# A change to a kernel

A Trainium2 kernel in Tile. Each change is traced through the code before it is run; then its result is given, and at the end why.

## The inputs

From the reference program:

~~~python
D_MODEL = 1024
BATCH = 1
SEQ = 256
DEPTH = 1
D_MIX = D_MODEL
N_MIXERS = 4
GROUP_W = D_MIX // N_MIXERS
CONF_KERNEL = 31
CONF_GROUPS = 4
GN_EPS = 1e-5
SCONV_KERNEL = 3
ATT_HEADS = 4
HEAD_DIM = GROUP_W // ATT_HEADS
MOBA_BLOCK = 256
MOBA_TOP_K = 3
Q_BLOCK = 128
LRU_BLOCKS = 4
LRU_BLOCK_W = GROUP_W // LRU_BLOCKS
LRU_CONV = 4
LRU_C = 8.0
D_FF = 4 * D_MODEL
RMS_EPS = 1e-6
CONF_COLS = 2 * GROUP_W
SC_COLS = 3 * GROUP_W
ATT_COLS = 3 * GROUP_W
LRU_COLS = 2 * GROUP_W
IN_COLS = CONF_COLS + SC_COLS + ATT_COLS + LRU_COLS
kernel_name = "hybrid_parallel_groups_moba_rglru_conv"
_drawn_inputs = setup_inputs
def setup_inputs(seed: int = 0) -> dict:
    key = jax.random.key(seed)
    ks = jax.random.split(key, 24)
    f32 = jnp.float32
    def nrm(k, shape, scale):
        return jax.random.normal(k, shape, f32) * scale
    def gain(k, shape):
        return 1.0 + 0.05 * jax.random.normal(k, shape, f32)
    u = jax.random.uniform(ks[20], (DEPTH, GROUP_W), f32, 0.9, 0.999)
    base = u ** (1.0 / LRU_C)
    lru_lam = jnp.log(base) - jnp.log1p(-base)
    return {
        "x": jax.random.normal(ks[0], (BATCH, SEQ, D_MODEL), f32),
        "pre_mix_g": gain(ks[1], (DEPTH, D_MODEL)),
        "w_in": nrm(ks[2], (DEPTH, D_MODEL, IN_COLS), D_MODEL ** -0.5),
        "conf_dw_w": nrm(ks[3], (DEPTH, CONF_KERNEL, GROUP_W), CONF_KERNEL ** -0.5),
        "conf_dw_b": nrm(ks[4], (DEPTH, GROUP_W), 0.02),
        "conf_gn_g": gain(ks[5], (DEPTH, GROUP_W)),
        "conf_gn_b": nrm(ks[6], (DEPTH, GROUP_W), 0.02),
        "sconv_w": nrm(ks[7], (DEPTH, SCONV_KERNEL, GROUP_W), SCONV_KERNEL ** -0.5),
        "lru_conv_w": nrm(ks[8], (DEPTH, LRU_CONV, GROUP_W), LRU_CONV ** -0.5),
        "lru_conv_b": nrm(ks[9], (DEPTH, GROUP_W), 0.02),
        "lru_wa": nrm(ks[10], (DEPTH, LRU_BLOCKS, LRU_BLOCK_W, LRU_BLOCK_W), LRU_BLOCK_W ** -0.5),
        "lru_ba": nrm(ks[11], (DEPTH, GROUP_W), 0.02),
        "lru_wx": nrm(ks[12], (DEPTH, LRU_BLOCKS, LRU_BLOCK_W, LRU_BLOCK_W), LRU_BLOCK_W ** -0.5),
        "lru_bx": nrm(ks[13], (DEPTH, GROUP_W), 0.02),
        "lru_lam": lru_lam,
        "w_out": nrm(ks[14], (DEPTH, D_MIX, D_MODEL), D_MIX ** -0.5),
        "post_mix_g": gain(ks[15], (DEPTH, D_MODEL)),
        "pre_mlp_g": gain(ks[16], (DEPTH, D_MODEL)),
        "mlp_w1": nrm(ks[17], (DEPTH, D_MODEL, D_FF), D_MODEL ** -0.5),
        "mlp_w2": nrm(ks[18], (DEPTH, D_FF, D_MODEL), D_FF ** -0.5),
        "post_mlp_g": gain(ks[19], (DEPTH, D_MODEL)),
    }
def setup_inputs(seed=0):
    import zlib
    import numpy as np
    out = dict(_drawn_inputs(seed))
    spreads = {}
    factors = {'conf_dw_b': 3.614, 'conf_gn_b': 7.267, 'lru_ba': 59.076, 'lru_bx': 35.296}
    for name, (base, spread) in spreads.items():
        noise = np.random.default_rng([zlib.crc32(name.encode()), seed]).standard_normal(out[name].shape)
        drawn = base * np.exp(spread * noise) if base else spread * noise
        out[name] = __import__('jax').numpy.asarray(drawn.astype(out[name].dtype))
    for name, factor in factors.items():
        out[name] = (out[name] * factor).astype(out[name].dtype)
    return out
~~~

## The kernel

This version passes the check below.

~~~python
from collections import deque
from contextlib import ExitStack
import concourse.bass as bass
import concourse.tile as tile
from concourse import mybir
from concourse.masks import make_identity
from concourse._compat import with_exitstack
F32 = mybir.dt.float32
F32R = mybir.dt.float32r
BF16 = mybir.dt.bfloat16
AF = mybir.ActivationFunctionType
ALU = mybir.AluOpType
AX = mybir.AxisListType
PSUM = bass.MemoryType.PSUM
P = 128
S = 256
D = 1024
KT = D // P
NW = 2048
WARM = 12
RMS_EPS = 1e-6
GN_EPS = 1e-5
CK, SK, LK = 31, 3, 4
HEADS = 4
HD = 64
SLOPES = [2.0 ** (-8.0 * (h + 1) / HEADS) for h in range(HEADS)]
C_CW, C_CB, C_GG, C_GB, C_SW = 0, 31, 32, 33, 34
C_LW, C_LB, C_BA, C_BX, C_LAM = 37, 41, 42, 43, 44
NPAR = 45
C_PRE = 2 * NPAR
C_MLP = C_PRE + KT
PCOLS = C_MLP + KT
HEAD = (("x0", "w0"), ("x1", "w1"), ("x2", "x3", "w2"), ("x4", "x5", "w3"), ("x6", "x7", "w4"), ("w5", "w6"), ("w7",))
HOFF = {b: PCOLS + i * S for i, b in enumerate(sum(HEAD, ()))}
HCOLS = PCOLS + 2 * KT * S
class InOrder:
    def __init__(self, tc, engine):
        self.tc, self.engine = tc, engine
    def __getattr__(self, name):
        f = getattr(self.engine, name)
        def issue(*args, **kwargs):
            ins = f(*args, **kwargs)
            return self.tc.keep_in_program_order(ins)
        return issue
@with_exitstack
def hybrid_layer(ctx, tc, x, head, win, wout, w1, w2, gates, rows, out):
    nc = tc.nc
    V, A, G, T, Q = (InOrder(tc, e) for e in (nc.vector, nc.scalar, nc.gpsimd, nc.tensor, nc.sync))
    cst = ctx.enter_context(tc.tile_pool(name="cst", bufs=1))
    wts = ctx.enter_context(tc.tile_pool(name="wts", bufs=4))
    big = ctx.enter_context(tc.tile_pool(name="big", bufs=1))
    few = ctx.enter_context(tc.tile_pool(name="few", bufs=2))
    wk_ctx = tc.tile_pool(name="wk", bufs=1)
    wk = wk_ctx.__enter__()
    pacc = ctx.enter_context(tc.tile_pool(name="pacc", bufs=1, space=PSUM))
    pmm = ctx.enter_context(tc.tile_pool(name="pmm", bufs=2, space=PSUM))
    psm = ctx.enter_context(tc.tile_pool(name="psm", bufs=2, space=PSUM))
    def sm(name):
        return psm.tile([P, 512], F32, tag="sm", name=name)
    def mm(name):
        return pmm.tile([P, 512], F32, tag="mm", name=name)
    seq = [("in", c) for c in (0, 1, 8, 5, 6, 7, 9, 3, 4, 2)]
    seq += [("out", c) for c in (3, 2, 1, 0)]
    seq += [("w1", 0)]
    for c in range(1, 16):
        seq += [("w1", c), ("w2", c - 1)]
    seq += [("w2", 15)]
    src = {"in": win, "out": wout, "w1": w1, "w2": w2}
    raw, hi, lo = {}, {}, {}
    def new_raw(n):
        k = seq[n]
        raw[k] = wts.tile([P, NW], F32, tag="raw", name=f"raw_{k[0]}{k[1]}")
        return raw[k], src[k[0]][k[1]]
    def load(n, parts=1):
        if n < len(seq):
            w, d = new_raw(n)
            for i in range(parts):
                c = slice(i * NW // parts, (i + 1) * NW // parts)
                Q.dma_start(w[:, c], d[:, c])
    def part(i, parts):
        return slice(i * NW // parts, (i + 1) * NW // parts)
    def split_hi(n, i=0, parts=1):
        if n < len(seq):
            k = seq[n]
            if i == 0:
                hi[k] = wts.tile([P, NW], F32R, tag="hi", name=f"hi_{k[0]}{k[1]}")
            c = part(i, parts)
            A.activation(hi[k][:, c], raw[k][:, c], AF.Copy)
    def split_lo(n, i=0, parts=1):
        if n < len(seq):
            k = seq[n]
            if i == 0:
                lo[k] = wts.tile([P, NW], F32R, tag="lo", name=f"lo_{k[0]}{k[1]}", bufs=3)
            c = part(i, parts)
            V.tensor_tensor(lo[k][:, c], raw[k][:, c], hi[k][:, c].bitcast(F32), op=ALU.subtract)
    def split(n, parts=1):
        for i in range(parts):
            split_hi(n, i, parts)
            split_lo(n, i, parts)
    prm = cst.tile([P, PCOLS], F32, name="prm")
    hd = big.tile([P, HCOLS], F32, tag="yy", name="hd")
    xs = [cst.tile([P, D], F32, name=f"x{t}") for t in range(2)]
    gw = wk.tile([P, 4, P], F32, name="gw")
    c = 0
    for blocks in HEAD:
        n = HOFF[blocks[-1]] + S
        Q.dma_start(hd[:, c:n], head[:, c:n])
        c = n
    def hb(b):
        return hd[:, HOFF[b]:HOFF[b] + S]
    def xpair(k):
        a, b = HOFF[f"x{k}"], HOFF[f"x{k + 1}"] - HOFF[f"x{k}"]
        return hd[:, a:a + 2 * b].rearrange("p (k c) -> p k c", c=b)[:, :, :S]
    load(1, 2)
    load(2, 2)
    load(3)
    warm = cst.tile([P, 256], BF16, name="warm")
    G.memset(warm, 0.0)
    pw = mm("warm")
    for _ in range(WARM):
        T.matmul(pw[:, :256], warm[:, :P], warm, start=True, stop=True)
    def pc(t, c, n=1):
        return prm[:, t * NPAR + c:t * NPAR + c + n]
    eps_r = cst.tile([P, 1], F32, name="eps_r")
    G.memset(eps_r, RMS_EPS)
    eps_g = cst.tile([P, 1], F32, name="eps_g")
    G.memset(eps_g, GN_EPS)
    ones = cst.tile([P, 1], F32, name="ones")
    G.memset(ones, 1.0)
    ident = cst.tile([P, P], F32, name="ident")
    G.memset(ident, 1.0)
    G.affine_select(out=ident, in_=ident, pattern=[[-1, P]], compare_op=ALU.is_equal, fill=0.0, base=0,
                    channel_multiplier=1)
    hF = wts.tile([P, KT, S], F32, tag="hi", name="hF")
    hT = big.tile([P, KT, S], F32R, tag="hT", name="hT")
    hL = big.tile([P, KT, S], F32R, tag="hL", name="hL")
    sq = [wk.tile([P, 2, 2, S], F32, name="sq", tag=t) for t in ("sqx", "pTs")]
    sq = [q[:, i] for q in sq for i in range(2)]
    def bank(b, name):
        return mm(name) if b < 0 else pacc.tile([P, 512], F32, tag=f"acc{b}", name=name)
    pu0 = [bank(b, f"pu0_{j}") for j, b in enumerate((-1, 0))]
    def native(k):
        for j in range(2):
            T.matmul(pu0[j][:, :S], hb(f"w{k}")[:, j * P:(j + 1) * P], hF[:, k, :], start=(k == 0), stop=(k == KT - 1))
    lam = hd[:, C_LAM:C_LAM + NPAR + 1:NPAR]
    spn = cst.tile([P, 2], F32, name="spn")
    spp = cst.tile([P, 2], F32, name="spp")
    nl = wk.tile([P, 2], F32, name="nl")
    ab = wk.tile([P, 2], F32, name="ab")
    e = wk.tile([P, 2], F32, name="e")
    sr = wk.tile([P, 2], F32, name="sr")
    s2 = wk.tile([P, 2], F32, name="s2")
    q = wk.tile([P, 2], F32, name="q_")
    A.preload_act_table(AF.Exp)
    def hf(k):
        V.tensor_scalar(hF[:, k, :], hb(f"x{k}"), hd[:, C_PRE + k:C_PRE + k + 1], None, op0=ALU.mult)
    def square(k):
        A.activation(sq[k // 2], xpair(k), AF.Square)
    def add(a, b):
        V.tensor_tensor(a, a, b, op=ALU.add)
    def h_hi(k):
        A.activation(hT[:, k:k + 2, :], hF[:, k:k + 2, :], AF.Copy)
    def h_lo(k):
        V.tensor_tensor(hL[:, k:k + 2, :], hF[:, k:k + 2, :], hT[:, k:k + 2, :].bitcast(F32), op=ALU.subtract)
    hf(0)
    hf(1)
    V.tensor_scalar(nl, lam, -1.0, None, op0=ALU.mult)
    square(0)
    h_hi(0)
    hf(2)
    V.tensor_tensor(ab, nl, lam, op=ALU.max)
    A.activation(e, ab, AF.Exp, scale=-1.0)
    G.tensor_copy(prm, hd[:, :PCOLS])
    hf(3)
    square(2)
    hf(4)
    add(sq[0], sq[1])
    square(4)
    h_hi(2)
    hf(5)
    add(sq[0], sq[2])
    square(6)
    A.preload_act_table(AF.Sqrt)
    hf(6)
    hf(7)
    add(sq[0], sq[3])
    V.tensor_scalar(sr, e, 2.0, None, op0=ALU.add)
    add(sq[0][:, 0], sq[0][:, 1])
    V.reciprocal(sr, sr)
    h_hi(4)
    h_hi(6)
    h_lo(0)
    h_lo(2)
    for k in range(5):
        native(k)
    R1 = cst.tile([P, S], F32, name="R1")
    R2 = cst.tile([P, S], F32, name="R2")
    rstd = cst.tile([P, 2], F32, name="rstd")
    pss = sm("pss")
    for t in range(2):
        T.matmul(pss[:, t:t + 1], sq[0][:, 0, t * P:(t + 1) * P], ones, start=True, stop=True)
    A.activation(rstd, pss[:, 0:2], AF.Sqrt, bias=eps_r, scale=1.0 / D)
    V.reciprocal(rstd, rstd)
    h_lo(4)
    native(5)
    pr = sm("pR")
    for t in range(2):
        T.transpose(pr[:, t * P:(t + 1) * P], rstd[:, t:t + 1].to_broadcast([P, P]), ident)
    native(6)
    native(7)
    G.tensor_tensor(sr, sr, e, op=ALU.mult)
    G.tensor_tensor(s2, sr, sr, op=ALU.mult)
    G.tensor_scalar(q, s2, 1.0 / 19, 1.0 / 17, op0=ALU.mult, op1=ALU.add)
    for n in (15, 13, 11, 9, 7, 5, 3, 1):
        G.tensor_tensor(q, q, s2, op=ALU.mult)
        G.tensor_scalar(q, q, 1.0 / n, None, op0=ALU.add)
    G.tensor_tensor(q, q, sr, op=ALU.mult)
    G.tensor_scalar(q, q, 2.0, None, op0=ALU.mult)
    G.tensor_scalar(nl, nl, 0.0, None, op0=ALU.max)
    G.tensor_tensor(q, q, nl, op=ALU.add)
    G.tensor_scalar(spn, q, -8.0, None, op0=ALU.mult)
    G.tensor_scalar(spp, q, 4.0, None, op0=ALU.mult)
    zpad = wk.tile([P, 2, CK - 1 + S], F32, name="zpad")
    G.memset(zpad[:, :, :CK - 1], 0.0)
    xpad = wk.tile([P, 2, LK - 1 + S], F32, name="xpad")
    G.memset(xpad[:, :, :LK - 1], 0.0)
    cpad = wk.tile([P, 2, SK - 1 + S], F32, name="cpad")
    G.memset(cpad[:, :, :SK - 1], 0.0)
    identb = cst.tile([P, P], BF16, name="identb")
    G.tensor_copy(identb, ident)
    bones = cst.tile([P, P], F32, name="bones")
    G.memset(bones, 0.0)
    G.memset(bones[0:64, 0:64], 1.0 / 64)
    G.memset(bones[64:128, 64:128], 1.0 / 64)
    bone2 = cst.tile([P, 2], F32, name="bone2")
    G.memset(bone2, 0.0)
    G.memset(bone2[0:64, 0:1], 1.0 / 64)
    G.memset(bone2[64:128, 1:2], 1.0 / 64)
    dist = wk.tile([P, S], F32, name="dist")
    G.iota(dist, pattern=[[1, S]], base=-P, channel_multiplier=-1, allow_small_or_imprecise_dtypes=True)
    G.affine_select(out=dist, in_=dist, pattern=[[-1, S]], compare_op=ALU.is_ge, fill=-1e30, base=P,
                    channel_multiplier=1)
    alibi = wk.tile([P, HEADS, S], BF16, name="alibi")
    vaug = wk.tile([P, 2, HEADS, HD + 1], F32, name="vaug")
    G.memset(vaug[:, :, :, HD:HD + 1], 1.0)
    yy = big.tile([P, 2, KT, S], F32R, tag="yy", name="yy")
    yT, yL = yy[:, 0], yy[:, 1]
    st = {}
    def f3(name, bufs=1, tag=None):
        return wk.tile([P, 2, S], F32, name=name, tag=tag or name, bufs=bufs)
    def y_hi_(k, yf):
        A.activation(yT[:, k:k + 2, :], yf, AF.Copy)
    def y_lo_(k, yf):
        V.tensor_tensor(yL[:, k:k + 2, :], yf, yT[:, k:k + 2, :].bitcast(F32), op=ALU.subtract)
    def two(pu):
        return pu.rearrange("p (j t) -> p j t", j=2)
    def proj(n, between=None):
        c = seq[n][1]
        pu = mm(f"pu{c}")
        H, L = hi["in", c], lo["in", c]
        for j in range(2):
            if j and between:
                between()
            o = pu[:, j * S:(j + 1) * S]
            for k in range(KT):
                ws = slice(j * 1024 + k * P, j * 1024 + (k + 1) * P)
                T.matmul(o, H[:, ws], hT[:, k, :], start=(k == 0), stop=False)
                T.matmul(o, H[:, ws], hL[:, k, :], start=False, stop=False)
                T.matmul(o, L[:, ws], hT[:, k, :], start=False, stop=(k == KT - 1))
        return two(pu)
    def proj_v(n):
        c = seq[n][1]
        pu = mm(f"pu{c}")
        H = hi["in", c].rearrange("p (j k n) -> p k j n", j=2, k=KT)
        L = lo["in", c].rearrange("p (j k n) -> p k j n", j=2, k=KT)
        for t in range(2):
            o = pu[:, t * S:(t + 1) * S]
            for k in range(KT):
                a, b = hT[:, k, t * P:(t + 1) * P], hL[:, k, t * P:(t + 1) * P]
                T.matmul(o, a, H[:, k], start=(k == 0), stop=False)
                T.matmul(o, a, L[:, k], start=False, stop=False)
                T.matmul(o, b, H[:, k], start=False, stop=(k == KT - 1))
        return two(pu)
    cacc = f3("cacc")
    taps = [deque((j, t) for j in range(1, CK)) for t in range(2)]
    def tap(j, t):
        V.scalar_tensor_tensor(cacc[:, t, :], zpad[:, t, j:j + S], pc(t, C_CW + j), cacc[:, t, :],
                               op0=ALU.mult, op1=ALU.add)
    def run_taps(n, t=None):
        c = t if t is not None else int(len(taps[1]) > len(taps[0]))
        for _ in range(n):
            c = c if taps[c] else 1 - c
            if taps[c]:
                tap(*taps[c].popleft())
            c = c if t is not None else 1 - c
    def conf_gate(t):
        g = st["cg", t] = wk.tile([P, S], F32, name="cg", tag="la")
        V.tensor_tensor(g, pu[t][0], R1, op=ALU.mult)
        s = st["sig", t] = wk.tile([P, S], F32, name="sig", tag="lt")
        A.activation(s, g, AF.Sigmoid)
    def conf_val(t):
        g = st["cg", t]
        V.tensor_tensor(g, pu[t][1], R1, op=ALU.mult)
        V.tensor_tensor(zpad[:, t, CK - 1:], g, st["sig", t], op=ALU.mult)
        A.activation(cacc[:, t, :], zpad[:, t, 0:S], AF.Identity, scale=pc(t, C_CW), bias=pc(t, C_CB))
    def gn_mean():
        pm = sm("pm")
        for t in range(2):
            T.matmul(pm[:, t * S:(t + 1) * S], bones, cacc[:, t, :], start=True, stop=True)
        zc = st["zc"] = f3("zc", tag="xc")
        V.tensor_tensor(zc, cacc, two(pm), op=ALU.subtract)
        st["zsq"] = f3("zsq", tag="rg")
        A.activation(st["zsq"], zc, AF.Square)
    def gn_var():
        pv = sm("pvar")
        for t in range(2):
            for i in range(2):
                c = (2 * t + i) * 2
                T.matmul(pv[:, c:c + 2], st["zsq"][:, t, i * P:(i + 1) * P], bone2, start=True, stop=True)
        rs = st["rs"] = wk.tile([P, 8], F32, name="rs")
        A.activation(rs, pv[:, 0:8], AF.Sqrt, bias=eps_g)
        V.reciprocal(rs, rs)
        rx = st["rx"] = f3("rx", tag="ig").rearrange("p j t -> p (j t)")
        A.activation(rx.rearrange("p (c n) -> p c n", n=64), rs.unsqueeze(2).to_broadcast([P, 8, 64]), AF.Copy)
        A.preload_act_table(AF.Silu)
    def gn_out():
        pr = sm("prs")
        for c in range(4):
            T.transpose(pr[:, c * P:(c + 1) * P], st["rx"][:, c * P:(c + 1) * P], ident)
        zc = st["zc"]
        y = st["cy"] = f3("yf", bufs=2)
        for t in range(2):
            V.tensor_tensor(zc[:, t, :], zc[:, t, :], pr[:, t * S:(t + 1) * S], op=ALU.mult)
            for o in (yT, y):
                A.activation(o[:, t, :], zc[:, t, :], AF.Silu, scale=pc(t, C_GG), bias=pc(t, C_GB))
        A.preload_act_table(AF.Sqrt)
    def gn_lo():
        y = st["cy"]
        for t in range(2):
            split_lo(13, t, 2)
            V.tensor_tensor(yL[:, t, :], y[:, t, :], yT[:, t, :].bitcast(F32), op=ALU.subtract)
    def scaled(o, pu, r=None):
        V.tensor_tensor(o, pu, (R1 if r is None else r)[:, None, :].to_broadcast([P, 2, S]), op=ALU.mult)
    def lru_conv(pu):
        scaled(xpad[:, :, LK - 1:], pu)
        xc = st["xc"] = f3("xc")
        for t in range(2):
            A.activation(xc[:, t, :], xpad[:, t, 0:S], AF.Identity, scale=pc(t, C_LW), bias=pc(t, C_LB))
    def lru_taps():
        xc = st["xc"]
        for j in range(1, LK):
            for t in range(2):
                V.scalar_tensor_tensor(xc[:, t, :], xpad[:, t, j:j + S], pc(t, C_LW + j), xc[:, t, :],
                                       op0=ALU.mult, op1=ALU.add)
    def lru_gates():
        xc = st["xc"]
        for w, nm, cb in ((0, "rg", C_BA), (1, "ig", C_BX)):
            pg = sm("pg")
            for t in range(2):
                T.matmul(pg[:, t * S:(t + 1) * S], gw[:, 2 * w + t, :], xc[:, t, :], start=True, stop=True)
            g = st[nm] = f3(nm)
            for t in range(2):
                A.activation(g[:, t, :], pg[:, t * S:(t + 1) * S], AF.Sigmoid, bias=pc(t, cb))
    def lru_exp():
        a, th = f3("la"), f3("lt")
        for t in range(2):
            A.activation(a[:, t, :], st["rg"][:, t, :], AF.Exp, scale=spn[:, t:t + 1])
            A.activation(th[:, t, :], st["rg"][:, t, :], AF.Tanh, scale=spp[:, t:t + 1])
        st["la"], st["lt"] = a, th
    def lru_scan():
        a, th, b = st["la"], st["lt"], st["ig"]
        V.scalar_tensor_tensor(th, a, 1.0, th, op0=ALU.add, op1=ALU.mult)
        run_taps(1)
        V.tensor_tensor(b, b, th, op=ALU.mult)
        run_taps(1)
        h = f3("lh", tag="rg")
        for t in range(2):
            V.tensor_tensor_scan(h[:, t, :], a[:, t, :], b[:, t, :], 0.0, op0=ALU.mult, op1=ALU.add)
        run_taps(1)
        st["ly"] = f3("yf", bufs=2)
        V.tensor_tensor(st["ly"], h, st["ge"], op=ALU.mult)
    def evac(name, pu, tag=None, r=None):
        st[name] = f3(name, tag=tag)
        scaled(st[name], pu, r)
    def att_v(pu):
        for t in range(2):
            A.activation(vaug[:, t, :, 0:HD], pu[:, t, :].rearrange("p (h d) -> p h d", h=HEADS), AF.Copy,
                         scale=rstd[:, t:t + 1])
    def att_scores():
        q, k = st["q"], st["k"]
        st["p"] = wk.tile([P, HEADS, 3 * P], F32, name="prob", tag="sqx")
        st["ps"] = []
        for i in range(2):
            n = (i + 1) * P
            ps = [sm("psc") if i == 0 else pacc.tile([P, 512], F32, tag=f"acc{o}", name="psc1") for o in range(2)]
            ps = [x_[:, :2 * n].rearrange("p (h s) -> p h s", s=n) for x_ in ps]
            for j in range(2):
                for o in range(2):
                    rows_ = slice(o * HD, (o + 1) * HD)
                    T.matmul(ps[o][:, j, :], q[rows_, j, i * P:(i + 1) * P], k[rows_, j, 0:n],
                             start=True, stop=False)
                for o in range(2):
                    T.matmul(ps[o][:, j, :], identb, alibi[:, 2 * j + o, S - n:S], start=False, stop=True)
            st["ps"].append(ps)
    def att_softmax():
        p = st["p"]
        mx = wk.tile([P, 8], F32, name="mx")
        mn = wk.tile([P, 8], F32, name="mn")
        for i in range(2):
            ps = st["ps"][i]
            for o in range(2):
                V.tensor_reduce(mx[:, 4 * i + 2 * o:4 * i + 2 * o + 2], ps[o], axis=AX.X, op=ALU.max)
            run_taps(1)
            V.tensor_scalar(mn[:, 4 * i:4 * i + 4], mx[:, 4 * i:4 * i + 4], -0.125, None, op0=ALU.mult)
            for o in range(2):
                for j in range(2):
                    c = 4 * i + 2 * o + j
                    A.activation(p[:, 2 * j + o, (P if i else 0):(3 * P if i else P)], ps[o][:, j, :], AF.Exp,
                                 scale=0.125, bias=mn[:, c:c + 1])
    def att_ptrans():
        p = st["p"]
        pT = st["pT"] = wk.tile([P, 3, HEADS, P], F32, name="pTs", tag="pTs")
        for b in range(3):
            pt = sm("ptp") if b < 2 else bank(2, "ptp2")
            for h in range(HEADS):
                T.transpose(pt[:, h * P:(h + 1) * P], p[:, h, b * P:(b + 1) * P], ident)
            A.activation(pT[:, b], pt.rearrange("p (h q) -> p h q", h=HEADS), AF.Copy)
    def att_pv():
        pT, v = st["pT"], vaug
        ao = st["ao"] = wk.tile([P, 2, HEADS, HD], F32, name="ao")
        rc = wk.tile([P, 2, HEADS, 1], F32, name="rc")
        for i in range(2):
            po = sm("po")[:, 0:HEADS * (HD + 1)].rearrange("p (h d) -> p h d", h=HEADS)
            for h in range(HEADS):
                for b in range(i + 1):
                    T.matmul(po[:, h, :], pT[:, i + b, h, :], v[:, b, h, :], start=(b == 0), stop=(b == i))
            V.reciprocal(rc[:, i], po[:, :, HD:HD + 1])
            for h in range(HEADS):
                A.activation(ao[:, i, h, :], po[:, h, 0:HD], AF.Copy, scale=rc[:, i, h, :])
    def att_out():
        pt = sm("pao")
        for t in range(2):
            for i in range(2):
                T.transpose(pt[:, t * S + i * P:t * S + (i + 1) * P], st["ao"][:, i, 2 * t:2 * t + 2, :], ident)
        y_hi_(4, two(pt))
        run_taps(4)
        y_lo_(4, two(pt))
    def sc_conv(pu):
        V.tensor_tensor(cpad[:, :, SK - 1:], pu, st["sc_c"], op=ALU.mult)
        acc = st["sacc"] = f3("sacc", tag="k")
        for t in range(2):
            A.activation(acc[:, t, :], cpad[:, t, 0:S], AF.Copy, scale=pc(t, C_SW))
        run_taps(3)
        split_lo(11)
        for j in range(1, SK):
            for t in range(2):
                V.scalar_tensor_tensor(acc[:, t, :], cpad[:, t, j:j + S], pc(t, C_SW + j), acc[:, t, :],
                                       op0=ALU.mult, op1=ALU.add)
    gr = []
    def grow(i):
        g = cst.tile([P, D], F32, name=f"grow{i}")
        Q.dma_start(g, rows[i:i + 1, :].to_broadcast([P, D]))
        gr.append(g)
    pu = {}
    load(4)
    split_hi(1, 0, 2)
    A.activation(R1, pr[:, :S], AF.Copy)
    split_lo(1, 0, 2)
    h_lo(6)
    split_hi(1, 1, 2)
    A.preload_act_table(AF.Sigmoid)
    A.activation(R2, R1, AF.Square)
    pu[0] = [p_[:, :S] for p_ in pu0]
    conf_gate(0)
    split_lo(1, 1, 2)
    pu[1] = proj(1)
    pu[1] = [pu[1][:, t] for t in range(2)]
    split_hi(2, 0, 2)
    conf_val(0)
    split_hi(2, 1, 2)
    split_lo(2, 0, 2)
    run_taps(2, 0)
    split_lo(2, 1, 2)
    split_hi(3)
    pu[2] = proj(2)
    conf_gate(1)
    run_taps(1, 0)
    split_lo(3)
    split_hi(4)
    conf_val(1)
    load(5)
    Q.dma_start(gw, gates)
    run_taps(2, 0)
    run_taps(1)
    for h in range(HEADS):
        G.tensor_scalar(alibi[:, h, :], dist, 8.0 * SLOPES[h], None, op0=ALU.mult)
    pu[3] = proj(3)
    load(6)
    lru_conv(pu[2])
    split_lo(4)
    split_hi(5)
    lru_taps()
    pu[4] = proj(4)
    evac("q", pu[3])
    load(7)
    split_lo(5)
    split_hi(6)
    run_taps(10)
    lru_gates()
    pu[5] = proj_v(5)
    evac("k", pu[4])
    split_lo(6)
    load(8)
    load(9)
    load(10)
    V.tensor_tensor(st["ig"], st["ig"], st["xc"], op=ALU.mult)
    run_taps(6)
    split_hi(7)
    att_scores()
    lru_exp()
    split_lo(7)
    run_taps(3)
    pu[6] = proj(6)
    load(11)
    att_v(pu[5])
    split_hi(8)
    split_hi(9)
    att_softmax()
    split_lo(8)
    pu[7] = proj(7)
    A.activation(st["lt"], st["lt"], AF.Sqrt)
    evac("ge", pu[6])
    A.activation(st["ge"], st["ge"], AF.Gelu_apprx_tanh)
    A.preload_act_table(AF.Sqrt)
    att_ptrans()
    run_taps(2)
    lru_scan()
    Q.dma_start(xs[0], x[0:P, :])
    Q.dma_start(xs[1], x[P:, :])
    pu[8] = proj(8)
    split_lo(9)
    evac("sc_c", pu[7], tag="q", r=R2)
    y_hi_(6, st["ly"])
    split_hi(10)
    grow(0)
    y_lo_(6, st["ly"])
    run_taps(1)
    split_lo(10)
    run_taps(6)
    split_hi(11)
    att_pv()
    pu[9] = proj(9)
    load(12)
    sc_conv(pu[8])
    load(13)
    load(14)
    att_out()
    run_taps(8)
    acc = [[pacc.tile([P, 512], F32, tag=f"acc{2 * t + h}", name=f"acc{t}{h}") for h in range(2)] for t in range(2)]
    def half(h):
        return slice(h * 512, (h + 1) * 512)
    def wide(name, c, a_hi, a_lo, t, o, cs, first, last):
        H, L = hi[name, c], lo[name, c]
        for k in range(2):
            a, b = a_hi(k, t), a_lo(k, t)
            w = slice(k * D + cs.start, k * D + cs.stop)
            T.matmul(o, a, H[:, w], start=first and k == 0, stop=False)
            T.matmul(o, a, L[:, w], start=False, stop=False)
            T.matmul(o, b, H[:, w], start=False, stop=last and k == 1)
    def mix(n, t, h):
        c = seq[n][1]
        wide("out", c, lambda k, t: yT[:, 2 * c + k, t * P:(t + 1) * P],
             lambda k, t: yL[:, 2 * c + k, t * P:(t + 1) * P], t, acc[t][h], half(h), n == 10, n == 13)
    def mix4(n):
        for t in range(2):
            for h in range(2):
                mix(n, t, h)
    mix4(10)
    y = f3("yf", bufs=2)
    split_hi(12)
    split_hi(13)
    split_hi(14)
    run_taps(2 * CK)
    scaled(st["sacc"], st["sacc"])
    mix(11, 0, 0)
    mix(11, 0, 1)
    gn_mean()
    V.tensor_tensor(y, pu[9], st["sacc"], op=ALU.mult)
    y_hi_(2, y)
    split_lo(12, 0, 2)
    y_lo_(2, y)
    mix(11, 1, 0)
    gn_var()
    split_lo(12, 1, 2)
    load(15)
    load(16)
    mix(11, 1, 1)
    gn_out()
    gn_lo()
    h2 = big.tile([P, KT, S], F32R, tag="hT", name="h2T")
    h2L = big.tile([P, KT, S], F32R, tag="hL", name="h2L")
    x1 = xs
    q2 = [cst.tile([P, 1], F32, name=f"q2_{t}") for t in range(2)]
    us = [wk.tile([P, D], F32, name=f"u{t}", tag=("sqx", "pTs")[t]) for t in range(2)]
    sss = [few.tile([P, 2], F32, name="ss2") for t in range(2)]
    def row_u(t, h, g, u):
        V.tensor_tensor(u[:, half(h)], acc[t][h], g[:, half(h)], op=ALU.mult)
    def row_sq(t, h, ss):
        scr = few.tile([P, D], BF16, name="scr", bufs=1)
        A.activation(scr[:, :512], acc[t][h], AF.Square, accum_out=ss[:, h:h + 1])
        if h == 0:
            V.tensor_scalar(ss[:, 0:1], ss[:, 0:1], 1.0 / D, RMS_EPS, op0=ALU.mult, op1=ALU.add)
    def row_rstd(ss):
        r = few.tile([P, 1], F32, name="r")
        A.activation(r, ss[:, 1:2], AF.Sqrt, bias=ss[:, 0:1], scale=1.0 / D)
        V.reciprocal(r, r)
        return r
    pth = {}
    def h2_trans(t, h):
        for b in range(4):
            if t and h and b:
                pth[h, b] = bank(b, "ptha")
            elif h == 0:
                pth[h, b] = (mm, sm)[b % 2]("pth")
            elif t:
                pth[h, b] = pth[0, b][:, P:]
            elif b == 0:
                pth[h, b] = bank(1, "pthb")
            else:
                pth[h, b] = pth[h, 0][:, b * P:]
            T.transpose(pth[h, b][:, :P], x1[t][:, (4 * h + b) * P:(4 * h + b + 1) * P], ident)
    def h2_hi(t, h):
        for b in range(4):
            k = 4 * h + b
            A.activation(h2[:, k, t * P:(t + 1) * P], pth[h, b][:, :P], AF.Copy, scale=prm[:, C_MLP + k:C_MLP + k + 1])
    def h2_lo(t, h):
        for b in range(4):
            k = 4 * h + b
            o, i = (slice(None), k, slice(t * P, (t + 1) * P)), pth[h, b][:, :P]
            g = prm[:, C_MLP + k:C_MLP + k + 1]
            V.scalar_tensor_tensor(h2L[o], i, g, h2[o].bitcast(F32), op0=ALU.mult, op1=ALU.subtract)
    def x1_out(t, h, r, parts=1):
        for i in range(parts):
            c = slice(h * 512 + i * 512 // parts, h * 512 + (i + 1) * 512 // parts)
            V.scalar_tensor_tensor(x1[t][:, c], us[t][:, c], r, x1[t][:, c], op0=ALU.mult, op1=ALU.add)
    pz = []
    def up0(t, k, which):
        H, L = hi["w1", 0], lo["w1", 0]
        ws = slice(k * S, (k + 1) * S)
        for i in which:
            T.matmul(pz[0][:, t * S:(t + 1) * S], (h2, h2, h2L)[i][:, k, t * P:(t + 1) * P], (H, L, H)[i][:, ws],
                     start=(k == 0 and i == 0), stop=(k == KT - 1 and i == 2))
    for n in (12, 13):
        for h in range(2):
            mix(n, 0, h)
    split_lo(14, 0, 4)
    split_lo(14, 1, 4)
    for h in range(2):
        row_sq(0, h, sss[0])
        row_u(0, h, gr[0], us[0])
        if h == 0:
            split_lo(14, 2, 4)
    r0 = row_rstd(sss[0])
    x1_out(0, 0, r0)
    x1_out(0, 1, r0)
    mix(12, 1, 0)
    mix(12, 1, 1)
    split_hi(15, 0, 2)
    split_hi(15, 1, 2)
    split_lo(15, 0, 2)
    h2_trans(0, 0)
    h2_trans(0, 1)
    mix(13, 1, 0)
    h2_hi(0, 0)
    h2_lo(0, 0)
    h2_hi(0, 1)
    h2_lo(0, 1)
    row_sq(1, 0, sss[1])
    row_u(1, 0, gr[0], us[1])
    split_lo(14, 3, 4)
    mix(13, 1, 1)
    pz.append(bank(0, "pz"))
    for k in range(6):
        up0(0, k, (0, 1, 2))
    row_sq(1, 1, sss[1])
    r1 = row_rstd(sss[1])
    x1_out(1, 0, r1, 2)
    h2_trans(1, 0)
    for k in range(6, KT):
        up0(0, k, (0, 1, 2))
    row_u(1, 1, gr[0], us[1])
    h2_hi(1, 0)
    x1_out(1, 1, r1, 2)
    h2_lo(1, 0)
    for k in range(KT // 2):
        up0(1, k, (0, 1))
    h2_trans(1, 1)
    h2_hi(1, 1)
    h2_lo(1, 1)
    split_lo(15, 1, 2)
    for k in range(KT // 2):
        up0(1, k, (2,))
    for k in range(KT // 2, KT):
        up0(1, k, (0, 1))
    for k in range(KT // 2, KT):
        up0(1, k, (2,))
    load(17)
    grow(1)
    wk_ctx.__exit__(None, None, None)
    wk = ctx.enter_context(tc.tile_pool(name="wk2", bufs=2))
    mh, ml = {}, {}
    def up(c, between=None):
        pu = mm(f"pm{c}")
        H, L = hi["w1", c], lo["w1", c]
        for j in range(2):
            if j and between:
                between()
            o = pu[:, j * S:(j + 1) * S]
            for k in range(KT):
                ws = slice(k * S + j * P, k * S + (j + 1) * P)
                T.matmul(o, H[:, ws], h2[:, k, :], start=(k == 0), stop=False)
                T.matmul(o, H[:, ws], h2L[:, k, :], start=False, stop=False)
                T.matmul(o, L[:, ws], h2[:, k, :], start=False, stop=(k == KT - 1))
        return pu
    def relu2(pu):
        m = wk.tile([P, 512], F32, name="mr")
        A.activation(m, pu, AF.Relu)
        V.tensor_tensor(m, m, m, op=ALU.mult)
        return m
    def act(c, m):
        mh[c] = wk.tile([P, 512], F32R, name="mh", bufs=3)
        ml[c] = wk.tile([P, 512], F32R, name="ml", bufs=3)
        A.activation(mh[c], m, AF.Copy)
        V.tensor_tensor(ml[c], m, mh[c].bitcast(F32), op=ALU.subtract)
    m0 = relu2(pz[0])
    def act0():
        pt = sm("ptm")
        for f in range(2):
            for t in range(2):
                T.transpose(pt[:, f * S + t * P:f * S + (t + 1) * P], m0[:, t * S + f * P:t * S + (f + 1) * P], ident)
        act(0, pt)
        accs[1, 2] = sm("acd")[:, :256]
    cols = {(t, h): half(h) for t in range(2) for h in range(2)}
    cols[1, 1], cols[1, 2] = slice(512, 768), slice(768, 1024)
    accs = {k: bank(2 * k[0] + k[1], "acd")[:, :v.stop - v.start] for k, v in cols.items() if k != (1, 2)}
    def down(c, t, h):
        wide("w2", c, lambda k, t: mh[c][:, k * S + t * P:k * S + (t + 1) * P],
             lambda k, t: ml[c][:, k * S + t * P:k * S + (t + 1) * P], t, accs[t, h], cols[t, h], c == 0, c == 15)
    for n in range(14, len(seq)):
        name, c = seq[n]
        if name == "w1":
            pm_ = up(c, act0 if c == 1 else None) if c else None
        elif c < 14:
            for t, h in sorted(cols):
                down(c, t, h)
        load(n + 4)
        split(n + 2)
        if pm_ is not None:
            act(c, relu2(pm_))
            pm_ = None
        if n == 14:
            for t in range(2):
                scr = few.tile([P, D], BF16, name="scr", bufs=1)
                ss = few.tile([P, 1], F32, name="ss")
                A.activation(scr, x1[t], AF.Square, accum_out=ss)
                V.tensor_scalar(q2[t], ss, 1.0 / D, RMS_EPS, op0=ALU.mult, op1=ALU.add)
                V.reciprocal(q2[t], q2[t])
    u = [wk.tile([P, D], F32, name="u") for t in range(2)]
    sss = [few.tile([P, 3], F32, name="ss2") for t in range(2)]
    def last_sq(t, h):
        A.activation(scrl[:, :cols[t, h].stop - cols[t, h].start], accs[t, h], AF.Square, scale=q2[t],
                     accum_out=sss[t][:, h:h + 1])
    def last_u(t, h):
        V.scalar_tensor_tensor(u[t][:, cols[t, h]], accs[t, h], q2[t], gr[1][:, cols[t, h]],
                               op0=ALU.mult, op1=ALU.mult)
    def finish(t, pieces):
        n = 1 + t
        r = few.tile([P, 1], F32, name="r")
        A.activation(r, sss[t][:, n:n + 1], AF.Sqrt, bias=sss[t][:, n - 1:n], scale=1.0 / D)
        V.reciprocal(r, r)
        for a, b in pieces:
            c = slice(a, b)
            V.scalar_tensor_tensor(u[t][:, c], u[t][:, c], r, x1[t][:, c], op0=ALU.mult, op1=ALU.add)
            Q.dma_start(out[t * P:(t + 1) * P, c], u[t][:, c])
    def last_sum(t, h):
        if h == 0:
            V.tensor_scalar(sss[t][:, 0:1], sss[t][:, 0:1], 1.0 / D, RMS_EPS, op0=ALU.mult, op1=ALU.add)
        else:
            V.scalar_tensor_tensor(sss[t][:, 1:2], sss[t][:, 1:2], 1.0 / D, sss[t][:, 0:1], op0=ALU.mult, op1=ALU.add)
    scrl = few.tile([P, D], BF16, name="scr", bufs=1)
    for n in (14, 15):
        for h in range(2):
            down(n, 0, h)
    for h in range(2):
        last_sq(0, h)
        if h == 0:
            last_sum(0, 0)
        last_u(0, h)
    finish(0, ((0, 512), (512, 1024)))
    for h in range(3):
        for n in (14, 15):
            down(n, 1, h)
        last_sq(1, h)
        if h < 2:
            last_sum(1, h)
        last_u(1, h)
    finish(1, ((0, 384), (384, 768), (768, 1024)))
def kernel(**inputs):
    import numpy as np
    import concourse.bacc as bacc
    from concourse.bass_utils import run_bass_kernel_spmd
    a = {k: np.asarray(v) for k, v in inputs.items()}
    con = np.ascontiguousarray
    arrays = {}
    arrays["x"] = con(a["x"][0])
    w = a["w_in"][0].reshape(KT, P, 20, P)
    wi = w.reshape(KT, P, 10, 2, P).transpose(2, 1, 3, 0, 4).reshape(10, P, NW).copy()
    wi[1] = w[:, :, (3, 1)].transpose(1, 2, 0, 3).reshape(P, NW)
    arrays["win"] = wi
    arrays["wout"] = con(a["w_out"][0].reshape(4, 2, P, D).transpose(0, 2, 1, 3).reshape(4, P, NW))
    arrays["w1"] = con(a["mlp_w1"][0].reshape(KT, P, 16, 256).transpose(2, 1, 0, 3).reshape(16, P, NW))
    arrays["w2"] = con(a["mlp_w2"][0].reshape(16, 2, P, D).transpose(0, 2, 1, 3).reshape(16, P, NW))
    per = np.concatenate([a["conf_dw_w"][0], a["conf_dw_b"], a["conf_gn_g"], a["conf_gn_b"], a["sconv_w"][0],
                          a["lru_conv_w"][0], a["lru_conv_b"], a["lru_ba"], a["lru_bx"], a["lru_lam"]], axis=0)
    per = per.T.reshape(2, P, NPAR)
    blocks = {f"x{k}": a["x"][0][:, k * P:(k + 1) * P].T for k in range(KT)}
    blocks |= {f"w{k}": w[k][:, (2, 0)].reshape(P, S) for k in range(KT)}
    arrays["head"] = con(np.concatenate([per[0], per[1], a["pre_mix_g"].reshape(KT, P).T,
                                         a["pre_mlp_g"].reshape(KT, P).T] + [blocks[b] for b in sum(HEAD, ())], axis=1))
    gates = np.zeros((P, 4, P), a["lru_wa"].dtype)
    for w, nm in enumerate(("lru_wa", "lru_wx")):
        for b in range(4):
            r = (b % 2) * 64
            gates[r:r + 64, 2 * w + b // 2, r:r + 64] = a[nm][0, b]
    arrays["gates"] = gates
    arrays["rows"] = con(np.concatenate([a["post_mix_g"], a["post_mlp_g"]], axis=0))
    names = ("x", "head", "win", "wout", "w1", "w2", "gates", "rows")
    arrays = {n: arrays[n] for n in names}
    nc = bacc.Bacc("TRN2", target_bir_lowering=False, num_devices=1)
    args = [nc.dram_tensor(f"in_{n}_dram", v.shape, mybir.dt.from_np(v.dtype), kind="ExternalInput").ap()
            for n, v in arrays.items()]
    out = nc.dram_tensor("out_0_dram", (S, D), F32, kind="ExternalOutput").ap()
    with tile.TileContext(nc) as tc:
        hybrid_layer(tc, *args, out)
    r = run_bass_kernel_spmd(nc, [{f"in_{n}_dram": v for n, v in arrays.items()}], core_ids=[0])
    return r.results[0]["out_0_dram"].reshape(1, S, D)
~~~

## The check

Each version is built for the chip and then run in the instruction-level simulator with its race detector on. The run must end, and the outputs must be finite and agree with the reference within bounds. A version can fail by a data race, a semaphore race, a deadlock, NaN or inf, wrong values, a read of memory that it has not written, or a refusal by the build. The simulator fills memory that was never written with NaN and refuses most reads of bytes that still belong to an earlier tile. Tile gives a tile its slot at its first write; tiles of one tag take their slots in the order in which the code first writes them, while other ready work may be reordered; a deadlock over slots is found when the kernel is built.

## Change 1, to the kernel above

~~~diff
--- before.py
+++ after.py
@@ -138,7 +138,7 @@
     sq = [q[:, i] for q in sq for i in range(2)]
     def bank(b, name):
         return mm(name) if b < 0 else pacc.tile([P, 512], F32, tag=f"acc{b}", name=name)
-    pu0 = [bank(b, f"pu0_{j}") for j, b in enumerate((-1, 0))]
+    pu0 = [bank(b, f"pu0_{j}") for j, b in enumerate((0, 1))]
     def native(k):
         for j in range(2):
             T.matmul(pu0[j][:, :S], hb(f"w{k}")[:, j * P:(j + 1) * P], hF[:, k, :], start=(k == 0), stop=(k == KT - 1))
@@ -191,7 +191,7 @@
     h_hi(6)
     h_lo(0)
     h_lo(2)
-    for k in range(5):
+    for k in range(7):
         native(k)
     R1 = cst.tile([P, S], F32, name="R1")
     R2 = cst.tile([P, S], F32, name="R2")
@@ -199,27 +199,12 @@
     pss = sm("pss")
     for t in range(2):
         T.matmul(pss[:, t:t + 1], sq[0][:, 0, t * P:(t + 1) * P], ones, start=True, stop=True)
-    A.activation(rstd, pss[:, 0:2], AF.Sqrt, bias=eps_r, scale=1.0 / D)
-    V.reciprocal(rstd, rstd)
-    h_lo(4)
-    native(5)
-    pr = sm("pR")
-    for t in range(2):
-        T.transpose(pr[:, t * P:(t + 1) * P], rstd[:, t:t + 1].to_broadcast([P, P]), ident)
-    native(6)
     native(7)
-    G.tensor_tensor(sr, sr, e, op=ALU.mult)
-    G.tensor_tensor(s2, sr, sr, op=ALU.mult)
-    G.tensor_scalar(q, s2, 1.0 / 19, 1.0 / 17, op0=ALU.mult, op1=ALU.add)
-    for n in (15, 13, 11, 9, 7, 5, 3, 1):
-        G.tensor_tensor(q, q, s2, op=ALU.mult)
-        G.tensor_scalar(q, q, 1.0 / n, None, op0=ALU.add)
-    G.tensor_tensor(q, q, sr, op=ALU.mult)
-    G.tensor_scalar(q, q, 2.0, None, op0=ALU.mult)
-    G.tensor_scalar(nl, nl, 0.0, None, op0=ALU.max)
-    G.tensor_tensor(q, q, nl, op=ALU.add)
-    G.tensor_scalar(spn, q, -8.0, None, op0=ALU.mult)
-    G.tensor_scalar(spp, q, 4.0, None, op0=ALU.mult)
+    def row_of_rstd():
+        pr = sm("pR")
+        for t in range(2):
+            T.transpose(pr[:, t * P:(t + 1) * P], rstd[:, t:t + 1].to_broadcast([P, P]), ident)
+        A.activation(R1, pr[:, :S], AF.Copy)
     zpad = wk.tile([P, 2, CK - 1 + S], F32, name="zpad")
     G.memset(zpad[:, :, :CK - 1], 0.0)
     xpad = wk.tile([P, 2, LK - 1 + S], F32, name="xpad")
@@ -243,6 +228,18 @@
     alibi = wk.tile([P, HEADS, S], BF16, name="alibi")
     vaug = wk.tile([P, 2, HEADS, HD + 1], F32, name="vaug")
     G.memset(vaug[:, :, :, HD:HD + 1], 1.0)
+    G.tensor_tensor(sr, sr, e, op=ALU.mult)
+    G.tensor_tensor(s2, sr, sr, op=ALU.mult)
+    G.tensor_scalar(q, s2, 1.0 / 19, 1.0 / 17, op0=ALU.mult, op1=ALU.add)
+    for n in (15, 13, 11, 9, 7, 5, 3, 1):
+        G.tensor_tensor(q, q, s2, op=ALU.mult)
+        G.tensor_scalar(q, q, 1.0 / n, None, op0=ALU.add)
+    G.tensor_tensor(q, q, sr, op=ALU.mult)
+    G.tensor_scalar(q, q, 2.0, None, op0=ALU.mult)
+    G.tensor_scalar(nl, nl, 0.0, None, op0=ALU.max)
+    G.tensor_tensor(q, q, nl, op=ALU.add)
+    G.tensor_scalar(spn, q, -8.0, None, op0=ALU.mult)
+    G.tensor_scalar(spp, q, 4.0, None, op0=ALU.mult)
     yy = big.tile([P, 2, KT, S], F32R, tag="yy", name="yy")
     yT, yL = yy[:, 0], yy[:, 1]
     st = {}
@@ -254,19 +251,20 @@
         V.tensor_tensor(yL[:, k:k + 2, :], yf, yT[:, k:k + 2, :].bitcast(F32), op=ALU.subtract)
     def two(pu):
         return pu.rearrange("p (j t) -> p j t", j=2)
-    def proj(n, between=None):
+    def passes(o, H, L, x_hi, x_lo, ws, between=None):
+        for i, (w, h) in enumerate(((H, x_hi), (H, x_lo), (L, x_hi))):
+            for k in range(KT):
+                T.matmul(o, w[:, ws(k)], h[:, k, :], start=(i == 0 and k == 0), stop=(i == 2 and k == KT - 1))
+            if between and i == 0:
+                between()
+    def proj_half(n, pu, j, between=None):
         c = seq[n][1]
-        pu = mm(f"pu{c}")
-        H, L = hi["in", c], lo["in", c]
+        passes(pu[:, j * S:(j + 1) * S], hi["in", c], lo["in", c], hT, hL,
+               lambda k: slice(j * 1024 + k * P, j * 1024 + (k + 1) * P), between)
+    def proj(n):
+        pu = mm(f"pu{seq[n][1]}")
         for j in range(2):
-            if j and between:
-                between()
-            o = pu[:, j * S:(j + 1) * S]
-            for k in range(KT):
-                ws = slice(j * 1024 + k * P, j * 1024 + (k + 1) * P)
-                T.matmul(o, H[:, ws], hT[:, k, :], start=(k == 0), stop=False)
-                T.matmul(o, H[:, ws], hL[:, k, :], start=False, stop=False)
-                T.matmul(o, L[:, ws], hT[:, k, :], start=False, stop=(k == KT - 1))
+            proj_half(n, pu, j)
         return two(pu)
     def proj_v(n):
         c = seq[n][1]
@@ -463,18 +461,23 @@
         gr.append(g)
     pu = {}
     load(4)
-    split_hi(1, 0, 2)
-    A.activation(R1, pr[:, :S], AF.Copy)
+    split_hi(1, 0, 4)
+    A.activation(rstd, pss[:, 0:2], AF.Sqrt, bias=eps_r, scale=1.0 / D)
+    V.reciprocal(rstd, rstd)
+    h_lo(4)
+    h_lo(6)
+    split_hi(1, 1, 4)
     split_lo(1, 0, 2)
-    h_lo(6)
+    pu1 = mm("pu1")
+    proj_half(1, pu1, 0, row_of_rstd)
+    pu[1] = [two(pu1)[:, t] for t in range(2)]
     split_hi(1, 1, 2)
     A.preload_act_table(AF.Sigmoid)
     A.activation(R2, R1, AF.Square)
     pu[0] = [p_[:, :S] for p_ in pu0]
     conf_gate(0)
     split_lo(1, 1, 2)
-    pu[1] = proj(1)
-    pu[1] = [pu[1][:, t] for t in range(2)]
+    proj_half(1, pu1, 1)
     split_hi(2, 0, 2)
     conf_val(0)
     split_hi(2, 1, 2)
~~~

### Trace

1. The hunks in order.
 - `pu0`: banks change from `(-1, 0)` (one `mm` slot plus `acc0`) to `(0, 1)` (`acc0`, `acc1`).
 - `native`: k 0..6 now issue before the `pss` matmuls.
 - The rstd activation, its reciprocal, `h_lo(4)` and the `pR` transposes leave that place; `native(7)` stays after `pss`; `row_of_rstd` is defined and holds `pR` and the `R1` copy.
 - The GpSimd series for `spn`/`spp` moves below the memsets, `dist` and `vaug`.
 - `proj` splits into `passes`, `proj_half` and `proj`; the matmul order becomes three passes over k.
 - The start of the main sequence: `split_hi(1)` in quarters then a half, rstd, `h_lo(4)`, `h_lo(6)`, `pu1` built in two halves with `row_of_rstd` between passes.

2. Banks. `pacc` already has tags acc0..acc3 with one bank each: `psc1` uses acc0 and acc1, `ptp2` uses acc2, and the `acc` list uses all four. With pmm 2 and psm 2 the total is 8 banks, unchanged. Does `pu0_1` in acc1 block a later tile? The next acc1 writer is `psc1` for o=1 in `att_scores`. The readers of `pu0` are `conf_gate(0)` (`pu[t][0]`) and `conf_val(0)` (`pu[t][1]`), both much earlier on V, and they do not depend on `att_scores`. Closed for acc0 and acc1 alike.

3. The `mm` ring, two slots. Before: warm, pu0_0, pu1, pu8. Now: warm slot 0, pu1 slot 1, pu8 (from `proj(2)`) slot 0, pu5 (`proj(3)`) slot 1, pu6 slot 0. Warm has no reader, so its slot frees after its matmuls. pu5 needs pu1 released, and pu1's last reader `conf_val(1)` comes before `pu[3] = proj(3)` in the V order, waiting on nothing from `proj(3)`. pu6 needs `lru_conv(pu[2])`, which is also earlier. No cycle.

4. The `psm` ring. `pss` is slot 0 and `pR` slot 1, as before. `pR`'s first write is inside `between()`, after `pss`. The next user is `pg` in `lru_gates`; it needs `pss` released by the rstd activation, long issued. Closed.

5. `native` order. Trip k=0: `start=True` into acc0 and acc1, separate banks, so neither clear reaches the other group. k=6 needs `hf(6)` and the DMA that brings `w6`; k=7 needs `hf(7)` and `w7`. All `hf` precede on V, and the head DMAs are first on the sync queue. The `pss` matmuls sit between k=6 and k=7 in another bank, so the open groups in acc0 and acc1 are untouched. `stop` still falls on k=7.

6. `pss` to rstd. `pss` reads `sq[0][:, 0, ...]`, last written by `add(sq[0][:, 0], sq[0][:, 1])`, earlier on V. `rstd` is now written after `split_hi(1, 0, 4)` on ScalarE. Is anything reading `rstd` or `R1` before that? `rstd` is next read by the transposes in `row_of_rstd`, called after the reciprocal; `R1` by the `R2` Square and `conf_gate(0)`, both after the call; `att_v` is far later. The old line `A.activation(R1, pr[:, :S], AF.Copy)` is removed, so no stale outer `pr` remains. Closed.

7. The table for Sqrt. `A.preload_act_table(AF.Sqrt)` comes before; only Copy activations lie between it and the rstd Sqrt, and the Sigmoid preload comes after the `R1` copy. The Trainium skill's ScalarE: Activation LUTs page says cheap functions such as copy appear in every set. Closed.

8. Splits of chunk 1. `part(0, 4)` is 0:512 and creates `hi["in", 1]`. `part(1, 4)` is 512:1024. `split_lo(1, 0, 2)` creates `lo` and reads 0:1024, all written. `split_hi(1, 1, 2)` has i=1, so no new tile, and writes 1024:2048. `split_lo(1, 1, 2)` covers 1024:2048. No gap or overlap. Does the quarter index with `i == 0` allocate twice? Only the first call has i=0. The hi ring is hF, in1, in8, in5, then in6 from `split_hi(4)`, which needs hF free: its readers end at `native(7)` and `h_lo(6)`, both earlier. Closed.

9. `passes` with j=0. i=0, k=0: `H[:, 0:128]` with `hT[:, 0, :]`, start true. k=7: `H[:, 896:1024]`. Then `between()`; then i=1 with H and hL, k 0..7; i=2 with L and hT, stop at k=7. For j=1 the slices run 1024..2048. Each of the 24 products appears once, as before; only the fp32 order changes. hT for all k was written by `h_hi(0,2,4,6)`; hL by `h_lo(0,2,4,6)`, with 4 and 6 now before this call.

10. Does the transpose between passes disturb the open pu1 group? `pR` is a separate bank. The PSUM page of the Trainium skill says a clear covers the written bank and quadrants only, so pu1's bits stay set and passes i=1, 2 accumulate. Then the j=1 start clears the bits of pu1's bank, after j=0's last matmul; data in columns 0:256 stay, and no later matmul adds to them. `pu[1]` is two column views, and no reader comes until `conf_gate(1)`. Good.

11. Wait cycle by engine order. TensorE: native, pss, native 7, pass 0, transposes, passes 1 and 2, j=1. ScalarE: quarter 0, rstd, quarter 1, `R1`, half 1, `R2`, Sigmoid. VectorE: reciprocal, `h_lo(4)`, `h_lo(6)`, `split_lo(1, 0, 2)`, `conf_gate(0)`, `split_lo(1, 1, 2)`. Pass 0 needs quarters 0 and 1, neither of which waits for TensorE beyond `pss`. The transposes need the reciprocal. `R1` needs the transposes. Pass 2 needs the first lo half, which does not wait on `R1`. j=1 needs the second lo half, after `conf_gate(0)`, after `R1`, after transposes already issued. Every arrow points backward. No deadlock.

12. The moved GpSimd series. It reads `sr` (V reciprocal), `e`, `nl`; nothing between the two places rebinds `q`, `s2`, `sr`, `e` or `nl` (the comprehension's `q` is local). Results `spn`, `spp` are first read in `lru_exp`, later. Operands are SBUF, legal for GpSimd, and these tiles have their own tags. The loop variable `n` is not needed afterwards. Closed.

13. Callers. `proj(2)`, `proj(3)`, `proj(4)`, `proj(6)`..`proj(9)` pass one argument; `up` has its own `between`. `two` and `hi`/`lo` exist when `proj_half` runs. `pu{c}` with c=1 is made only by `mm("pu1")`. No SBUF tile is added, so there is no space question.

14. Forecast. No fault was found. The riskiest new access is the open pu1 accumulation with `pR` transposes in its middle, closed by `pr = sm("pR")` being another bank, followed by `R1`'s later first read, closed by the call order. The version is expected to pass.

Verdict before the run: it passes the check (chance of passing: 94 in 100).

### Result

The version passed the check. It also gave the right result on a Trainium2 chip.

## Why change 1 passed

A near version read memory that it had not written, or went out of bounds:

~~~text
RuntimeError: Attempt to read data for sbuf tensor hi_in1_243 (id: 47) accessed memory that's uninitialized
~~~

From that version to this one:

~~~diff
--- before.py
+++ after.py
@@ -258,10 +258,12 @@
             if between and i == 0:
                 between()
-    def proj(n, between=None):
+    def proj_half(n, pu, j, between=None):
         c = seq[n][1]
-        pu = mm(f"pu{c}")
+        passes(pu[:, j * S:(j + 1) * S], hi["in", c], lo["in", c], hT, hL,
+               lambda k: slice(j * 1024 + k * P, j * 1024 + (k + 1) * P), between)
+    def proj(n):
+        pu = mm(f"pu{seq[n][1]}")
         for j in range(2):
-            passes(pu[:, j * S:(j + 1) * S], hi["in", c], lo["in", c], hT, hL,
-                   lambda k: slice(j * 1024 + k * P, j * 1024 + (k + 1) * P), None if j else between)
+            proj_half(n, pu, j)
         return two(pu)
     def proj_v(n):
@@ -467,6 +469,7 @@
     split_hi(1, 1, 4)
     split_lo(1, 0, 2)
-    pu[1] = proj(1, row_of_rstd)
-    pu[1] = [pu[1][:, t] for t in range(2)]
+    pu1 = mm("pu1")
+    proj_half(1, pu1, 0, row_of_rstd)
+    pu[1] = [two(pu1)[:, t] for t in range(2)]
     split_hi(1, 1, 2)
     A.preload_act_table(AF.Sigmoid)
@@ -475,4 +478,5 @@
     conf_gate(0)
     split_lo(1, 1, 2)
+    proj_half(1, pu1, 1)
     split_hi(2, 0, 2)
     conf_val(0)
~~~

The place most easily broken is the half-written weight tile of chunk 1. Before `pu1` is started, ScalarE has issued for this tile only `split_hi(1, 0, 4)` and `split_hi(1, 1, 4)`, columns 0 to 1023 of `hi["in", 1]`; `split_lo(1, 0, 2)` covers the same columns of the low part. `proj_half(1, pu1, 0, row_of_rstd)` reads only `j * 1024 + k * P` with j = 0, so 0 to 1023. Columns 1024 to 2047 are written by `split_hi(1, 1, 2)` and `split_lo(1, 1, 2)`, and only then does `proj_half(1, pu1, 1)` read them.

The near version called `proj(1, row_of_rstd)` at the first place. Its loop ran j = 1 there too, so its matmuls read columns 1024 to 2047 of `hi_in1` ahead, in program order, of `split_hi(1, 1, 2)`. The message names that tile, `hi_in1_243`, as uninitialized; the first offending matmul is likely the j = 1, k = 0 one of the first pass. The rule comes from the code and the message: a read placed before its write in the traced program has no earlier write to depend on.

The second risk, transposes inside an open accumulation, is held by `pr = sm("pR")`: another bank, and the PSUM page confines a clear to the written bank and quadrants.

The trace in hindsight. The forecast was right. Steps 8, 9 and 11 together decide it: step 8 recounts to 0:512, 512:1024 and 1024:2048, step 9 gives j = 1 the columns 1024 to 2048, and step 11 places j = 1 after the second low half. Step 14 ranked the open pu1 group as riskiest; the near run failed instead on the ordering closed in those steps.

In step 3 the tile is named from `seq[n][1]`, so `proj(2)` makes pu8, `proj(3)` pu5 and `proj(4)` pu6, as the step says. The run settles the ring doubts of steps 2 to 4 for this build. No step rested on left-out lines.

To carry over. When a projection is split so that its first half starts before all its weights are converted, compare the columns each half reads with the conversion calls that precede it in program order.
